# A change to a kernel

A Trainium2 kernel in raw Bass. Each change is traced through the code before it is run; then its result is given, and at the end why.

## The inputs

From the reference program:

~~~python
D_MODEL = 1024
BATCH = 1
SEQ = 256
DEPTH = 4
N_MIXERS = 3
N_FOX_LAYERS = (DEPTH + 2) // 3
N_HGRN_LAYERS = (DEPTH + 1) // 3
N_CONV_LAYERS = DEPTH // 3
FOX_HEADS = 16
FOX_HEAD_DIM = D_MODEL // FOX_HEADS
FOX_BLOCK = 128
FOX_IN_WIDTH = 3 * D_MODEL + FOX_HEADS
FORGET_BIAS_INIT = 1.0
HGRN_EXPAND = 128
HGRN_HEADS = D_MODEL // HGRN_EXPAND
HGRN_KEY_DIM = HGRN_EXPAND
HGRN_VAL_DIM = D_MODEL // HGRN_HEADS
HGRN_KEY_WIDTH = HGRN_HEADS * HGRN_KEY_DIM
HGRN_VAL_WIDTH = HGRN_HEADS * HGRN_VAL_DIM
HGRN_IN_WIDTH = 2 * HGRN_KEY_WIDTH + 2 * HGRN_VAL_WIDTH
HGRN_CHUNK = 64
CONV_WIDTH = 3
N_GROUPS = 4
EXPERTS_PER_GROUP = 8
N_EXPERTS = N_GROUPS * EXPERTS_PER_GROUP
TOP_K = 2
EXPERT_DIM = 256
DEEPNORM_ALPHA = (2 * DEPTH) ** 0.25
DEEPNORM_BETA = (8 * DEPTH) ** -0.25
LN_EPS = 1e-5
RMS_EPS = 1e-6
kernel_name = 'hybrid_fox_hgrn2_shortconv_hmoe_deepnorm'
_drawn_inputs = setup_inputs
def setup_inputs(seed: int = 0) -> dict:
    key = jax.random.key(seed)
    ks = jax.random.split(key, 22)
    d = D_MODEL
    return {
        'x': _normal(ks[0], (BATCH, SEQ, d), 1.0),
        'ln_mix_g': 1.0 + _normal(ks[1], (DEPTH, d), 0.02),
        'ln_mix_b': _normal(ks[2], (DEPTH, d), 0.02),
        'ln_ffn_g': 1.0 + _normal(ks[3], (DEPTH, d), 0.02),
        'ln_ffn_b': _normal(ks[4], (DEPTH, d), 0.02),
        'fox_w_in': _normal(ks[5], (N_FOX_LAYERS, d, FOX_IN_WIDTH), d ** -0.5),
        'fox_b_f': FORGET_BIAS_INIT + _normal(ks[6], (N_FOX_LAYERS, FOX_HEADS), 0.1),
        'fox_w_out': _normal(ks[7], (N_FOX_LAYERS, d, d), d ** -0.5 * DEEPNORM_BETA),
        'hgrn_w_in': _normal(ks[8], (N_HGRN_LAYERS, d, HGRN_IN_WIDTH), d ** -0.5),
        'hgrn_lb_logits': _normal(ks[9], (DEPTH, HGRN_KEY_WIDTH), 0.1),
        'hgrn_norm_g': 1.0 + _normal(ks[10], (N_HGRN_LAYERS, HGRN_VAL_DIM), 0.02),
        'hgrn_w_out': _normal(ks[11], (N_HGRN_LAYERS, HGRN_VAL_WIDTH, d), HGRN_VAL_WIDTH ** -0.5 * DEEPNORM_BETA),
        'conv_w_in': _normal(ks[12], (N_CONV_LAYERS, d, 3 * d), d ** -0.5),
        'conv_w': _normal(ks[13], (N_CONV_LAYERS, CONV_WIDTH, d), CONV_WIDTH ** -0.5),
        'conv_w_out': _normal(ks[14], (N_CONV_LAYERS, d, d), d ** -0.5 * DEEPNORM_BETA),
        'moe_w_group': _normal(ks[15], (DEPTH, d, N_GROUPS), d ** -0.5),
        'moe_b_group': _normal(ks[16], (DEPTH, N_GROUPS), 0.01),
        'moe_w_expert': _normal(ks[17], (DEPTH, d, N_EXPERTS), d ** -0.5),
        'moe_b_expert': _normal(ks[18], (DEPTH, N_EXPERTS), 0.01),
        'moe_w_gate': _normal(ks[19], (DEPTH, N_EXPERTS, d, EXPERT_DIM), d ** -0.5),
        'moe_w_up': _normal(ks[20], (DEPTH, N_EXPERTS, d, EXPERT_DIM), d ** -0.5),
        'moe_w_down': _normal(ks[21], (DEPTH, N_EXPERTS, EXPERT_DIM, d), EXPERT_DIM ** -0.5 * DEEPNORM_BETA),
    }
def setup_inputs(seed=0):
    import zlib
    import numpy as np
    out = dict(_drawn_inputs(seed))
    spreads = {}
    factors = {'fox_b_f': 3.877,
     'hgrn_lb_logits': 6.402,
     'hgrn_norm_g': 7.12,
     'moe_b_group': 8.0,
     'moe_b_expert': 8.0}
    for name, (base, spread) in spreads.items():
        noise = np.random.default_rng([zlib.crc32(name.encode()), seed]).standard_normal(out[name].shape)
        drawn = base * np.exp(spread * noise) if base else spread * noise
        out[name] = __import__('jax').numpy.asarray(drawn.astype(out[name].dtype))
    for name, factor in factors.items():
        out[name] = (out[name] * factor).astype(out[name].dtype)
    return out
~~~

## The kernel

This version passes the check below. Parts that the changes do not touch are left out, as marked.

~~~python
import math
from contextlib import ExitStack
import numpy as np
import concourse.bass as bass
from concourse import mybir
F32 = mybir.dt.float32
I32 = mybir.dt.int32
ACT = mybir.ActivationFunctionType
ALU = mybir.AluOpType
AX = mybir.AxisListType.X
P = 128
D = 1024
KD = D // P
T = 256
TC = T // P
DEPTH = 4
# ... lines 17 to 19 left out
NG, EG = 4, 8
NE = NG * EG
ED = 256
FC = ED // P
HB = 512
NH = D // HB
# ... lines 26 to 29 left out
W = P // QE
# ... lines 31 to 35 left out
UNIT = 4096
RING = 6
EARLY = 5
# ... lines 39 to 43 left out
KINDS = [layer % 3 for layer in range(DEPTH)]
# ... lines 45 to 55 left out
    e0, e1, e2, e3, e4, last = range(RING, SLOTS)
# ... lines 57 to 102 left out
MIXER_TABLES = CONST_AT["iota"][0]
SHARED = KD * T + MIXER_TABLES + KD * (NG + NE)
MOE_SCRATCH = UNIT - SHARED
EARLY_AT = 5072
# ... lines 107 to 110 left out
SOON = 6
PRODUCTS = ((1, "x", "A"), (2, "w", "V"), (6, "x", "A"), (5, "z", "A"), (4, "v", "V"), (7, "x", "A"), (3, "z", "V"))
JOINED = [(0, 0), (1, 1), (0, 1), (1, 0)]
OUT_BANKS = {1: 0, 2: 4, 6: 0, 5: 5, 3: 5, 7: 0, 4: 6}
# ... lines 115 to 120 stand in the diff
        self.no, self.bank, self.drains = {}, {}, {}
        self.of = {"A": 0, "V": 0}
        self.user, self.before = {}, {}
    def add(self, key, bank, drainers):
        self.no[key] = len(self.no) + 1
        self.bank[key], self.drains[key] = bank, []
        for d in drainers:
            self.of[d] += 1
            self.drains[key].append((d, self.of[d]))
        self.before[key] = self.user.get(bank)
        self.user[bank] = key
    def mark(self, name, banks):
        self.before[name] = [self.user[b] for b in banks if b in self.user]
def X_ORDER(j):
    return [(c, half) for half in range(2) for c in range(TC)] if j >= 0 and j % 2 else [(c, half) for c in range(TC) for half in range(2)]
def X_DRAINS(j, c, half):
    return "AV"[c] if j < 0 else ("AA", "VV")[c if j % 2 else half]
def plan():
    f = Fills()
    turn = [0]
    def rot(n, base=0):
        turn[0] += 1
        return base + turn[0] % n
    def transposed_x(j):
# ... lines 145 to 159 stand in the diff
            if p == 3:
                between()
            f.add((name, l, p), banks[at], drainer)
    transposed_x(-1)
    for l in range(DEPTH):
        kind = KINDS[l]
        if kind == 0:
            for name, drainer in (("q", "A"), ("k", "V")):
# ... lines 168 to 183 left out
        elif kind == 1:
# ... lines 185 to 210 left out
            for c in range(TC):
                f.add(("oT", l, c, 0), 6 - 3 * c, "A")
            f.add(("pv", l, h), 1, "V")
        else:
            seven("c", l)
            seven("h", l)
            for m, at in enumerate((1, 2, 3, 7)):
                f.add(("b", l, m), at, "V")
                if m == 0:
# ... lines 220 to 226 stand in the diff
            transposed_x(2 * l + 1)
    return f
FILLS = plan()
def build(nc, a, out):
    with ExitStack() as ctx:
        def sb(name, shape, dt=F32):
            return ctx.enter_context(nc.sbuf_tensor(name, shape, dt))
        def sem(name):
            return ctx.enter_context(nc.semaphore(name))
        ring = sb("ring", [P, RING, UNIT])
        x = sb("x", [P, TC, D])
        affine_t = sb("affine_t", [P, 2 * DEPTH, 2, KD])
        const = sb("const", [P, CONST.shape[1] - MIXER_TABLES])
        memory = sb("memory", [P, SHARED + EARLY_AT + EARLY * UNIT])
        work = memory[:, SHARED:]
        extra = work[:, O_AT + TC * D:]
        small = sb("small", [P, 512])
        b_router = sb("b_router", [P, DEPTH, NG + NE])
# ... lines 245 to 250 left out
        ident, ones, tri, strict = (table(n) for n in ("ident", "ones", "tri", "strict"))
        ln_eps = table("eps")
        causal, iota, rev, join = (table(n) for n in ("causal", "iota", "rev", "join"))
        def region(t, at, shape):
            n = int(np.prod(shape))
            v = t[:, at:at + n]
            if len(shape) == 1:
                return v
            names = "abcd"[:len(shape)]
            spec = f"p ({' '.join(names)}) -> p {' '.join(names)}"
            return v.rearrange(spec, **{k: s for k, s in zip(names[:-1], shape[:-1])})
        xT = region(memory, 0, [KD, T])
        w_router = region(memory, KD * T + MIXER_TABLES, [KD, NG + NE])
# ... lines 264 to 294 left out
        rows = {0: region(work, EARLY_AT + (EARLY - 1) * UNIT, [2, D]), 1: region(work, 8192, [2, D]), 2: region(work, 6400, [2, D])}
# ... lines 296 to 325 left out
        rank = region(scratch, 2816, [TC, NE])
# ... lines 327 to 335 left out
        lnv = region(small, 30, [TC])
        rstd = region(small, 32, [TC])
        nt = region(small, 34, [TC])
        nmr = region(small, 36, [TC])
        lg = region(small, 40, [TC, NG + NE])
        gm = region(small, 112, [TC])
        eq = region(small, 114, [TC, EG])
# ... lines 343 to 348 stand in the diff
        gsum = region(small, 228, [TC])
        den = region(small, 230, [TC])
        w1 = region(small, 232, [TC])
        w2 = region(small, 234, [TC])
        cmax = region(small, 236, [1])
        lb_in_sb = region(small, 240, [DEPTH, KD])
        lb_e = region(small, 272, [DEPTH, KD])
# ... lines 356 to 358 left out
        const_in, b_in, w_r_in, wf_in, taps_in, lb_in, cum_in, norm_in = (
            sem(n) for n in ("const_in", "b_in", "w_r_in", "wf_in", "taps_in", "lb_in", "cum_in", "norm_in"))
        x_in = [sem(f"x_in{c}") for c in range(TC)]
        affine_in, last_in, tables_in, spans_in, soon_in = (sem(n) for n in ("affine_in", "last_in", "tables_in", "spans_in", "soon_in"))
        unit_in = [sem(f"unit_in{s}") for s in range(SLOTS)]
        part_in, half_in = [sem(f"part_in{s}") for s in range(1, PARTS)], sem("half_in")
        unit_used, half_ready = sem("unit_used"), sem("half_ready")
        columns_used, columns_ready = sem("columns_used"), sem("columns_ready")
        pair_gathered, pair_ready = sem("pair_gathered"), sem("pair_ready")
        bank_filled = sem("bank_filled")
        drained_by = {"A": sem("drained_act"), "V": sem("drained_dve")}
        x_ready, z_ready = [sem(f"x_ready{c}") for c in range(TC)], sem("z_ready")
        nmr_ready, last_ready = sem("nmr_ready"), sem("last_ready")
        var_ready, seed_ready = sem("var_ready"), sem("seed_ready")
        ones_set = sem("ones_set")
        dve_step, act_step = sem("dve_step"), sem("act_step")
        lfz_ready, lfe_ready, lf_ready = sem("lfz_ready"), sem("lfe_ready"), sem("lf_ready")
# ... lines 376 to 382 stand in the diff
        sg_ready, qd_ready, kd_ready, ssq_ready, on_ready = (
            sem(n) for n in ("sg_ready", "qd_ready", "kd_ready", "ssq_ready", "on_ready"))
        ssqe_ready, rms_seed = sem("ssqe_ready"), sem("rms_seed")
        on_soon, pool_step = sem("on_soon"), sem("pool_step")
        odd_ready, level_picked = sem("odd_ready"), sem("level_picked")
        products_made, two_ready = sem("products_made"), sem("two_ready")
        pad_set, z_made = sem("pad_set"), sem("z_made")
        dge_ready, ege_ready, picked_ready, most_ready = (sem(n) for n in ("dge_ready", "ege_ready", "picked_ready", "most_ready"))
        rank_ready = sem("rank_ready")
        MOE = ("sel_ready", "gathered", "xw_ready", "silu_ready", "h_ready", "hT_filled", "hT_ready",
               "y0_ready", "y1_ready", "sel_made")
        first = {n: sem(f"{n}_1") for n in MOE}
        more = {n: sem(f"{n}_n") for n in MOE + ("combined", "shifted")}
        first["unit_used"], more["unit_used"] = unit_used, sem("unit_used_n")
        more_in = [sem(f"more_in{s}") for s in range(RING)]
        out_written = sem("out_written")
        def spare(sems):
            return FREE if sems is more else 0
        def filled(key):
            return bank_filled, FILLS.no[key]
        def drained(key, part=-1):
            engine, count = FILLS.drains[key][part]
            return drained_by[engine], count
        def nmr_count(j, c):
            return 3 * (j // 2) + (c + 1 if j % 2 == 0 else TC + 1)
        def bank(key, n=HB, at=0):
            return psum[:, FILLS.bank[key], at:at + n]
# ... lines 410 to 426 left out
        def more_path(eng, l, runs, body):
            eng.wait_ge(most_ready, l + 1)
            over = eng.value_load(most[0:1, l:l + 1], min_val=0, max_val=1)
# ... lines 430 to 434 left out
        def _(sp):
            def load(at, *unit):
                if unit == ("mix", 0, 0):
                    for s in range(PARTS):
                        cols = slice(s * UNIT // PARTS, (s + 1) * UNIT // PARTS)
                        sp.dma_start(slot(*unit)[:, cols], a["units"][at][:, cols]).then_inc(
                            part_in[s - 1] if s else unit_in[SLOT_OF[unit]], 16)
                elif unit[0] == "moe" and unit[2] == NQ * QU - 1:
                    at = PACKED + unit[1]
                    for j in range(FC):
                        cols = slice(j * UNIT // FC, (j + 1) * UNIT // FC)
                        sp.dma_start(slot(*unit)[:, cols], a["units"][at][:, cols]).then_inc(
                            half_in if j else unit_in[SLOT_OF[unit]], 16)
                else:
                    sp.dma_start(slot(*unit), a["units"][at]).then_inc(unit_in[SLOT_OF[unit]], 16)
            def mixer(l):
                for m in range(MIX_UNITS[KINDS[l]]):
                    if m >= RING:
                        sp.wait_ge(*mix_used(l, m - RING))
                    elif l:
                        before = [v for v in range(NQ * QU) if SLOT_OF["moe", l - 1, v] == SLOT_OF["mix", l, m]][-1]
                        sp.wait_ge(*moe_used(l - 1, before))
                    load(MIX_AT[l] + m, "mix", l, m)
                    if l and m == RING - 1:
                        sp.wait_ge(*moe_used(l - 1, NQ * QU - 1))
                        sp.dma_start(mixer_tables, a["const"][:, 0:MIXER_TABLES]).then_inc(tables_in, 16)
                        if KINDS[l] == 1:
                            sp.dma_start(tables, a["tables"]).then_inc(spans_in, 16)
# ... lines 463 to 469 stand in the diff
                elif s < RING:
                    sp.wait_ge(*mix_used(l, [m for m in range(MIX_UNITS[KINDS[l]]) if SLOT_OF["mix", l, m] == s][-1]))
                elif s == RING + {0: 4, 1: 1, 2: 1}[KINDS[l]] or KINDS[l] == 1 and s == RING + 2:
                    sp.wait_ge(*filled(("out", l, 5)))
                    sp.wait_ge(out_parts_ready, 4 * (l + 1))
                elif KINDS[l] == 1:
                    sp.wait_ge(*filled(("oT", l, TC - 1, 1)))
                elif KINDS[l] == 0 and s == RING + EARLY - 2:
                    sp.wait_ge(*filled(("v", l, 7)))
                elif KINDS[l] == 0 and s <= RING + 2:
                    sp.wait_ge(*filled(("O", l, HEADS // 2 - 1)))
                elif KINDS[l] == 2 and s == RING:
                    sp.wait_ge(*filled(("out", l, 4)))
                elif l:
                    sp.wait_ge(*moe_used(l - 1, NQ * QU - 1))
            def experts(l):
                for v in range(NQ * QU):
                    if v < SLOTS:
                        first_load(l, v)
                    else:
                        sp.wait_ge(*moe_used(l, v - SLOTS))
                    if v != SLOTS - 1:
                        load(MOE_AT[l] + v, "moe", l, v)
            def load_quad(l, q, u, to, into):
                sp.dma_start(to, a["units"][bass.ds(q * QU + (MOE_AT[l] + u), 1)].rearrange("n p c -> p (n c)")).then_inc(into, 16)
            def experts_more(l, runs):
                sp.wait_ge(unit_used, NQ * QU * (l + 1))
# ... lines 497 to 533 left out
            def step(ins):
                steps[0] += 1
                ins.then_inc(pool_step, 1)
                pool.wait_ge(pool_step, steps[0])
# ... lines 538 to 615 left out
        def _(pe):
# ... lines 617 to 619 left out
            def free(key):
                before = FILLS.before[key]
                for b in before if isinstance(before, list) else [before] if before else []:
                    for part in range(len(FILLS.drains[b])):
                        pe.wait_ge(*drained(b, part))
            def keep_busy(n, bank_no, blocks=HB // P):
                for _ in range(n):
                    nc.tensor.matmul(psum[:, bank_no, 0:blocks * P], ident, ident.unsqueeze(1).to_broadcast([P, blocks, P]), start=True, stop=True)
            def transposes(key, parts):
                free(key)
                for i, t in enumerate(parts):
                    last = nc.tensor.transpose(bank(key, P, i * P), t, ident)
                last.then_inc(bank_filled, 1)
            def x_transposes(j, c, half):
# ... lines 634 to 644 stand in the diff
                w = slot("mix", l, n).rearrange("p (s k c) -> p s k c", s=HB // P, k=KD)
                for m in range(2):
                    key = (name, l, m0 + m)
                    if between and m:
                        between()
                    free(key)
# ... lines 651 to 659 left out
                    last.then_inc(bank_filled, 1)
            def seven_products(l, n, name, sums, parts, between=None):
                left, right = (slot("mix", l, n + h).rearrange("p (k c) -> p k c", k=KD) for h in range(NH))
                low, high = slice(0, KD // 2), slice(KD // 2, KD)
# ... lines 664 to 670 left out
                for p, at, _ in PRODUCTS:
# ... lines 672 to 680 left out
                    tokens, weights = operands[p]
# ... lines 682 to 686 left out
                    last.then_inc(bank_filled, 1)
# ... lines 688 to 693 left out
            def late_residual(l, part):
                half, c = HALVES[part]
                pe.wait_ge(late_drained, 4 * l + part + 1)
                for i in range(4):
                    nc.tensor.matmul(psum[:, 4 + NH * c + half, i * P:(i + 1) * P], late_xT[KINDS[l]][:, 4 * half + i, c * P:(c + 1) * P], ident,
                                     start=False, stop=False, skip_group_check=True)
            def output_projection(l, lhs, lhs_wait, between=None):
                n = IN_UNITS[KINDS[l]]
                left, right = (slot("mix", l, n + h).rearrange("p (k c) -> p k c", k=KD) for h in range(NH))
# ... lines 703 to 717 stand in the diff
                if between:
                    between()
                free(("out", l, 2))
                product(2, lhs[:, high, 0:P], left[:, high], True)
                pe.wait_ge(sums_ready, sum_count + 2)
                pe.wait_ge(out_parts_ready, part_count + 2)
                free(("out", l, 6))
                product(6, sums[:, 1], parts[:, 1], False)
                free(("out", l, 5))
                product(5, sums[:, 0], parts[:, 0], True)
                free(("out", l, 3))
                pe.wait_ge(*landed("mix", l, n + 1))
                pe.wait_ge(sums_ready, sum_count + 4)
                product(3, sums[:, 3], right[:, high], False)
                free(("out", l, 7))
                pe.wait_ge(out_parts_ready, part_count + 3)
# ... lines 734 to 740 stand in the diff
                for m in range(2):
                    weights_unit(l, m, "q", 2 * m)
                key = ("fparts", l)
                free(key)
# ... lines 745 to 749 left out
                last.then_inc(bank_filled, 1)
# ... lines 751 to 753 left out
                pe.wait_ge(*drained(("fparts", l)))
                pe.wait_ge(tables_in, 16 * (l + 1))
                for c in range(TC):
                    last = nc.tensor.matmul(bank(key, HEADS, c * HEADS), f_parts[:, c * P:(c + 1) * P], join, start=True, stop=True)
                last.then_inc(bank_filled, 1)
# ... lines 759 to 762 left out
                pe.wait_ge(tables_in, 16 * (l + 1))
                nc.tensor.matmul(psum[0:HEADS, FILLS.bank[key], 0:T], lf[:, 0, :],
                                 mixer_tables[:, CONST_AT["tri"][0]:CONST_AT["ones"][1]], start=True, stop=False)
                nc.tensor.matmul(psum[0:HEADS, FILLS.bank[key], P:T], lf[:, 1, :], tri,
                                 start=False, stop=True).then_inc(bank_filled, 1)
# ... lines 768 to 915 left out
            def quad(sems, n, par, slots, ahead, last_quad, first_quad=False):
                pe.wait_ge(sems["h_ready"], n + FREE)
                for u in range(GU):
# ... lines 919 to 930 left out
                    for kk in range(KD // GU):
                        k = u * (KD // GU) + kk
                        for e in range(QE):
                            rows = slice(W * e, W * (e + 1))
# ... lines 935 to 956 left out
                def down(h):
# ... lines 958 to 961 left out
                    for j in range(FC):
                        for e in range(QE):
                            rows = slice(W * e, W * (e + 1))
# ... lines 965 to 976 left out
                def down_columns(b):
                    w = slots[GU + 1][0].rearrange("p (b j e c) -> p b e j c", b=2, e=QE, j=FC)
                    for j in range(FC):
                        for e in range(QE):
                            rows = slice(W * e, W * (e + 1))
# ... lines 982 to 1024 left out
            for c, half in X_ORDER(-1):
                x_transposes(-1, c, half)
            runs = 0
            for l in range(DEPTH):
                if KINDS[l] == 0:
                    attention(l, KINDS[:l].count(0))
                elif KINDS[l] == 1:
                    hgrn(l)
# ... lines 1033 to 1056 stand in the diff
                nc.tensor.matmul(bank(key, NE), strict, picked[:, 0, :], start=True, stop=True)
                nc.tensor.matmul(bank(key, 2 * NE, NE), ones, picked[:, 0, :].unsqueeze(1).to_broadcast([P, 2, NE]),
# ... lines 1059 to 1065 stand in the diff
                runs = more_path(pe, l, runs, experts_more)
                if l < DEPTH - 1:
                    free(("xT", 2 * l + 1, 0, 0))
                    keep_busy(3, FILLS.bank["xT", 2 * l + 1, 0, 0])
                    for c, half in X_ORDER(2 * l + 1):
                        x_transposes(2 * l + 1, c, half)
        @block.scalar
        def _(act):
            steps = [0]
            def step(ins):
                steps[0] += 1
                ins.then_inc(act_step, 1)
                act.wait_ge(act_step, steps[0])
            def drain(key, dst, src, func=ACT.Copy, **kw):
                act.wait_ge(*filled(key))
                nc.scalar.activation(dst, src, func, **kw).then_inc(drained_by["A"], 1)
            def scaled(j, k, dst, src):
                return nc.scalar.activation(dst, src, ACT.Identity, scale=affine_t[:, j, 0, k:k + 1], bias=affine_t[:, j, 1, k:k + 1])
            def x_drains(j, chunks):
                for c in chunks:
                    for half in range(2):
                        key = ("xT", j, c, half)
# ... lines 1088 to 1094 stand in the diff
                                if i % 2:
                                    ins.then_inc(drained_by["A"], 1)
            def o_drains(l, parts):
                for c, half in parts:
                    key = ("oT", l, c, half)
                    drain(key, oT[:, 4 * half:4 * half + 4, c * P:(c + 1) * P], bank(key).rearrange("p (k t) -> p k t", k=4))
            def seven_drains(name, l, to, products=(1, 6, 5, 7)):
                for p in products:
                    h, c = {1: (0, 0), 6: (1, 0), 5: (1, 1), 7: (0, 1)}[p]
                    drain((name, l, p), to[:, c, h * HB:(h + 1) * HB], bank((name, l, p)))
            def gate_blocks(name, l, to, func):
                for (h, c), p in zip(JOINED, (2, 4, 4, 3)):
                    act.wait_ge(*drained((name, l, p)))
# ... lines 1108 to 1113 left out
            def root(j, c):
                inverse_roots(mv[:, c, 1:2], lnv[:, c:c + 1], rstd[:, c:c + 1], var_ready, TC * j + c + 1, seed_ready, bias=ln_eps)
            def normalised(j, c, halves):
                act.wait_ge(nmr_ready, nmr_count(j, c))
                for h in halves:
# ... lines 1119 to 1131 stand in the diff
                if j < 2 * DEPTH - 1:
                    normalised(j, 0, range(NH))
                    x_drains(j, [0])
            def attention(l, j):
                for m in range(4):
# ... lines 1137 to 1142 left out
                    ins.then_inc(drained_by["A"], 1)
# ... lines 1144 to 1152 left out
                def weigh(h):
                    act.wait_ge(*drained(("S", l, h)))
# ... lines 1155 to 1163 left out
                for h in range(AHEAD, HEADS + LAG):
                    if h >= LAG and h % 2 == 0:
# ... lines 1166 to 1168 left out
                        drain(("PT", l, g), pT[:, g % 4, :], bank(("PT", l, g), 3 * P))
                    if h < HEADS:
                        weigh(h)
            def hgrn(l):
# ... lines 1173 to 1175 left out
                for h in range(NH):
# ... lines 1177 to 1179 left out
                    nc.scalar.activation(lbs[:, 0, cols], bank(key), ACT.Copy).then_inc(drained_by["A"], 1)
                for m in range(4):
                    drain(("q", l, m), qT[:, 2 * m:2 * m + 2, :], bank(("q", l, m)).rearrange("p (m t) -> p m t", m=2))
                for c in range(TC):
                    for half in range(2):
                        key = ("kT", l, c, half)
                        act.wait_ge(*filled(key))
                        heads, tokens = slice(4 * half, 4 * half + 4), slice(c * P, (c + 1) * P)
                        gates = bank(key).rearrange("p (k t) -> p k t", k=4)
                        nc.scalar.activation(fT[:, heads, tokens], gates, ACT.Copy)
                        nc.scalar.activation(kT[:, heads, tokens], gates, ACT.Copy, scale=-1.0, bias=1.0).then_inc(drained_by["A"], 1)
                        f = fg[:, c, half * HB:(half + 1) * HB]
                        nc.scalar.activation(f, f, ACT.Ln).then_inc(log_ready, 1)
                act.wait_ge(carried, l + 1)
                seven_drains("g", l, sg_sb)
                seven_drains("i", l, i_sb, [1])
                gate_blocks("g", l, sg_sb, ACT.Silu)
                seven_drains("i", l, i_sb, [6, 5, 7])
                nc.scalar.preload_act_table_set("natural_log_exp_and_others")
                for h in range(HH + 2):
                    if h < HH:
                        for c in range(TC):
                            key = ("E", l, h, c)
                            drain(key, qk[:, h % 2, c, 0:4, :], bank(key).rearrange("p (i t) -> p i t", i=4), ACT.Exp)
                        key = ("E", l, h, 2)
                        drain(key, qk[:, h % 2, :, CROSS, :], bank(key, T).rearrange("p (c t) -> p c t", c=TC), ACT.Exp)
                    if 1 <= h <= HH:
                        drain(("X", l, h - 1), scT[:, (h - 1) % 2, 2, :], bank(("X", l, h - 1), P))
# ... lines 1208 to 1233 left out
            def tokens(l, sems, n, par, half):
# ... lines 1235 to 1305 left out
        def _(dve):
            v = nc.vector
            steps = [0]
            def step(ins):
                steps[0] += 1
                ins.then_inc(dve_step, 1)
                dve.wait_ge(dve_step, steps[0])
            def over(t, n):
                return t.unsqueeze(len(t.shape)).to_broadcast([*t.shape, n])
            def x_drains(j, chunks):
                for c in chunks:
                    for half in range(2):
                        key = ("xT", j, c, half)
                        if j < 0:
                            dve.wait_ge(*filled(key))
                            v.tensor_copy(xT[:, 4 * half:4 * half + 4, P:T],
                                          bank(key).rearrange("p (k t) -> p k t", k=4)).then_inc(drained_by["V"], 1)
                            continue
                        if X_DRAINS(j, c, half) == "VV":
                            dve.wait_ge(*filled(key))
                            for k in range(4 * half, 4 * half + 4):
                                ins = v.tensor_scalar(xT[:, k, c * P:(c + 1) * P], bank(key, P, k % 4 * P), affine_t[:, j, 0, k:k + 1],
                                                      affine_t[:, j, 1, k:k + 1], ALU.mult, ALU.add)
                                if k % 2:
                                    ins.then_inc(drained_by["V"], 1)
# ... lines 1331 to 1333 left out
                v.tensor_copy(oT[:, 4:8, P:T], bank(key).rearrange("p (k t) -> p k t", k=4)).then_inc(drained_by["V"], 1)
# ... lines 1335 to 1339 left out
            def norm(j, lhs=None):
# ... lines 1341 to 1357 left out
                def normalised(c, halves=range(NH)):
                    for h in halves:
                        v.tensor_scalar(x[:, c, h * HB:(h + 1) * HB], z[c][h], mv[:, c, 0:1], rstd[:, c:c + 1],
                                        ALU.subtract, ALU.mult).then_inc(x_ready[c], 1)
# ... lines 1362 to 1378 left out
                elif j % 2:
# ... lines 1380 to 1384 left out
                    normalised(1)
                    if j < 2 * DEPTH - 1:
                        x_drains(j, [1])
                else:
                    l, sums = j // 2, out_sums[KINDS[j // 2]]
                    in_width = IN_UNITS[KINDS[l]]
                    later_sums(*token_sums(l, "out", lhs, sums))
# ... lines 1392 to 1397 stand in the diff
                    weight_sums(l, in_width, "out", out_parts[KINDS[l]], (4,))
                    added(l, 0, 1, 6)
                    added(l, 1, 1, 5)
                    added(l, 0, 1, 3)
                    step(v.bn_stats(stats[:, 0, 1, :], z[0][1]))
# ... lines 1403 to 1419 stand in the diff
                dve.wait_ge(*filled(("out", l, p)))
                ins = v.tensor_tensor(to, to, bank(("out", l, p)), ALU.add)
                if drains:
                    ins.then_inc(drained_by["V"], 1)
                    dve.wait_ge(*drained(("out", l, p)))
                else:
                    step(ins)
            def carry(l):
                if l:
                    dve.wait_ge(rows_in, 32 * l)
                for c in range(TC):
                    for half in range(2):
                        dve.wait_ge(*filled(("xT", 2 * l - 1, c, half)))
                if l:
                    dve.wait_ge(x_ready[0], 4 * l)
                    dve.wait_ge(x_ready[1], 4 * l)
                    g, b = (rows[KINDS[l]][:, i, :].unsqueeze(1).to_broadcast([P, TC, D]) for i in range(2))
                    step(v.scalar_tensor_tensor(out=x[:], in0=x[:], scalar=ALPHA, in1=g, op0=ALU.mult, op1=ALU.mult))
# ... lines 1438 to 1443 stand in the diff
                x11, x12, x21, x22 = (tokens[:, half, c * P:(c + 1) * P] for c in range(TC) for half in (low, high))
                s1, s2, s3, s4 = (sums[:, i] for i in range(4))
                v.tensor_tensor(s1, x21, x22, ALU.add).then_inc(sums_ready, 1)
# ... lines 1447 to 1450 left out
            def input_sums(l, sums):
                for c in range(TC):
                    for half in range(2):
                        dve.wait_ge(*drained(("xT", 2 * l - 1, c, half)))
# ... lines 1455 to 1458 left out
            def blocks(l, n):
                left, right = (slot("mix", l, n + h).rearrange("p (k c) -> p k c", k=KD) for h in range(NH))
# ... lines 1461 to 1489 left out
                    v.tensor_tensor(at(h, c), at(h, c), bank(key), ALU.add).then_inc(drained_by["V"], 1)
# ... lines 1491 to 1502 left out
                v.tensor_copy(f_parts, bank(key, T)).then_inc(drained_by["V"], 1)
# ... lines 1504 to 1523 left out
                v.tensor_scalar(cum[0:HEADS, 1, :], c16, -1.0, None, ALU.mult).then_inc(drained_by["V"], 1)
# ... lines 1525 to 1538 left out
                        v.tensor_copy(pT[:, g % 4, :], bank(key, 3 * P)).then_inc(drained_by["V"], 1)
# ... lines 1540 to 1543 left out
                        v.tensor_copy(oT[:, pair, :], bank(key, T)).then_inc(drained_by["V"], 1)
# ... lines 1545 to 1568 left out
            def hgrn(l):
# ... lines 1570 to 1609 left out
                for h in range(HH + 2):
# ... lines 1611 to 1635 left out
                    if 1 <= h <= HH:
# ... lines 1637 to 1643 left out
                        for i in range(1, NM):
# ... lines 1645 to 1648 left out
                            else:
                                ins.then_inc(drained_by["V"], TC)
                        dve.wait_ge(*drained(("sc", l, g, TC - 1)))
                        dve.wait_ge(*filled(("dg", l, g)))
                        v.copy_predicated(to, both(ident.bitcast(I32)), bank(("dg", l, g), T).rearrange("p (c t) -> p c t", c=TC)).then_inc(drained_by["V"], 1)
                    if h == HH + 1:
                        weight_sums(l, IN_UNITS[1], "out", out_parts[1], (1,))
                    if h >= 2:
# ... lines 1657 to 1661 left out
                        v.tensor_tensor(o_sb[:, :, cols], bank(key, T).rearrange("p (c v) -> p c v", c=TC),
                                        sg_sb[:, :, cols], ALU.mult).then_inc(drained_by["V"], 1)
                dve.wait_ge(*drained(key))
# ... lines 1665 to 1667 left out
                dve.wait_ge(ssqe_ready, 2)
                dve.wait_ge(rms_seed, 2)
                refine(y, val, tmp)
                for c in range(TC):
# ... lines 1672 to 1677 stand in the diff
                    for half in range(2):
                        dve.wait_ge(*drained(("oT", l, c, half)))
            def convolution(l):
                later = input_sums(l, conv_sums)
# ... lines 1682 to 1693 left out
                dve.wait_ge(*drained(("h", l, 2)))
# ... lines 1695 to 1697 left out
                dve.wait_ge(*drained(("h", l, 4)))
                gated(Z_ORDER[1:3])
                joined("h", l, hh_sb, [3])
                dve.wait_ge(*drained(("h", l, 3)))
# ... lines 1702 to 1706 left out
                for m in range(4):
                    two = slice(2 * m, 2 * m + 2)
                    for c in range(TC):
                        dve.wait_ge(*drained(("zT", l, c, m // 2)))
# ... lines 1711 to 1721 left out
                    v.tensor_tensor(yT[:, two, :], yT[:, two, :], bank(key).rearrange("p (m t) -> p m t", m=2),
                                    ALU.mult).then_inc(drained_by["V"], 1)
                weight_sums(l, IN_UNITS[2], "out", out_parts[2], (3,))
                dve.wait_ge(*drained(("b", l, 3)))
# ... lines 1726 to 1738 stand in the diff
                    ins = v.scalar_tensor_tensor(out=eq[:, c, 0:NG], in0=lg[:, c, 0:NG], scalar=gm[:, c:c + 1], in1=rev[:, 0:NG],
                                                 op0=ALU.is_equal, op1=ALU.mult)
                step(ins)
                step(v.tensor_reduce(vm, eq[:, :, 0:NG], AX, ALU.max))
                for c in range(TC):
                    ins = v.tensor_scalar(away[:, c, :], eq[:, c, 0:NG], vm[:, c:c + 1], -BIG, ALU.is_lt, ALU.mult)
# ... lines 1745 to 1756 left out
                v.tensor_tensor(dge[:, :, NG], best[:, :, 1], best[:, :, 0], ALU.subtract).then_inc(dge_ready, 1)
# ... lines 1758 to 1761 left out
                v.tensor_reduce(cmax, bank(key, NE, 2 * NE), AX, ALU.max).then_inc(drained_by["V"], 1)
# ... lines 1763 to 1862 left out
def packed_affine(inputs):
    rows = [[inputs[f"ln_{sub}_{name}"][l] for name in "gb"] for l in range(DEPTH) for sub in ("mix", "ffn")]
# ... lines 1865 to 1881 left out
~~~

## The check

Each version is built for the chip and then run in the instruction-level simulator with its race detector on. The run must end, and the outputs must be finite and agree with the reference within bounds. A version can fail by a data race, a semaphore race, a deadlock, NaN or inf, wrong values, a read of memory that it has not written, or a refusal by the build. The simulator fills memory that was never written with NaN and refuses most reads of bytes that still belong to an earlier tile.

## Change 1, to the kernel above

~~~diff
--- before.py
+++ after.py
@@ -115,6 +115,9 @@
 Z_ORDER = [(0, 0), (0, 1), (1, 1), (1, 0)]
 HALVES = [(half, c) for half in range(2) for c in range(TC)]
 SEVEN = [("v", 0), ("fg", 1), ("g", 1), ("i", 1), ("c", 2), ("h", 2), ("v", 3)]
+RAW_AFTER = {(0, 0): 2, (0, 1): 3, (1, 1): 7, (1, 0): 4}
+RAW_IN = {3: (0, 0), 7: (0, 1), 4: (1, 1)}
+RAW_BANKS = {(0, 0): 1, (0, 1): 2, (1, 1): 3, (1, 0): 0}
 SUMS = [("in", 0), ("out", 0), ("in", 1), ("out", 1), ("in", 2), ("out", 2), ("in", 3), ("out", 3)]
 class Fills:
     def __init__(self):
@@ -145,15 +148,16 @@
         for c, half in X_ORDER(j):
             f.add(("xT", j, c, half), rot(4), X_DRAINS(j, c, half))
     def out(l, between=lambda: None):
-        for p in (1, 2, 6, 5, 3, 7):
+        f.add(("gsum", l), 7, "V")
+        for p in (1, 2, 6, 5, 3, 7, 4):
+            if p in RAW_IN:
+                f.add(("xT", 2 * l, *RAW_IN[p]), RAW_BANKS[RAW_IN[p]], "A")
             f.add(("out", l, p), OUT_BANKS[p], "V")
             if p == 1:
                 between()
-        for half in range(2):
-            f.add(("xT", 2 * l, 0, half), 1 + half, X_DRAINS(2 * l, 0, half))
-        f.add(("out", l, 4), OUT_BANKS[4], "V")
-        for half in range(2):
-            f.add(("xT", 2 * l, 1, half), (3, 0)[half], X_DRAINS(2 * l, 1, half))
+        f.add(("xT", 2 * l, 1, 0), RAW_BANKS[1, 0], "V")
+        for c in range(TC):
+            f.add(("logits", l, c), 4 + c, "V")
     def seven(name, l, between=lambda: None):
         banks = {at: rot(8) for at in "xwzv"}
         for p, at, drainer in PRODUCTS:
@@ -220,7 +224,6 @@
                     for (half, c), to in zip(HALVES, (0, 4, 5, 6)):
                         f.add(("zT", l, c, half), to, "A")
         out(l, lambda: [f.add(("oT", l, c, 1), 2 + c, "AV"[c]) for c in range(TC)] if kind == 1 else None)
-        f.add(("logits", l), 1, "V")
         f.add(("rank", l), 2, "V")
         f.mark(("moe banks", l), range(4))
         if l < DEPTH - 1:
@@ -343,6 +346,8 @@
         best_at = region(small, 130, [TC, EG]).bitcast(mybir.dt.uint32)
         vm = region(small, 146, [TC])
         away = region(small, 148, [TC, NG])
+        router_sums = region(small, 40, [2, NG + NE])
+        router_rows = region(small, 240, [2, NG + NE])
         best = region(small, 156, [TC, EG])
         dge = region(small, 208, [TC, NG + 1])
         ege = region(small, 218, [TC, NG + 1])
@@ -376,7 +381,7 @@
         p_ready, rsum_ready, p_normal = sem("p_ready"), sem("rsum_ready"), sem("p_normal")
         sums_ready, parts_ready, gate_ready = sem("sums_ready"), sem("parts_ready"), sem("gate_ready")
         out_parts_ready = sem("out_parts_ready")
-        rows_in, carried = sem("rows_in"), sem("carried")
+        rows_in, carried, weighted = sem("rows_in"), sem("carried"), sem("weighted")
         late_scaled, late_filled, late_drained = sem("late_scaled"), sem("late_filled"), sem("late_drained")
         fg_ready, log_ready = sem("fg_ready"), sem("log_ready")
         lbx_ready, lbe_ready, diag_ready = sem("lbx_ready"), sem("lbe_ready"), sem("diag_ready")
@@ -463,7 +468,7 @@
             def first_load(l, v):
                 s = SLOT_OF["moe", l, v]
                 if s == SLOTS - 1:
-                    sp.wait_ge(*filled(("logits", l)))
+                    sp.wait_ge(*filled(("logits", l, TC - 1)))
                     sp.dma_start(slot("moe", l, v)[:, 0:KD * T], a["units"][MOE_AT[l] + v][:, 0:KD * T]).then_inc(soon_in, 16)
                     sp.wait_ge(*filled(("rank", l)))
                     sp.dma_start(slot("moe", l, v)[:, KD * T:], a["units"][MOE_AT[l] + v][:, KD * T:]).then_inc(unit_in[s], 16)
@@ -634,11 +639,14 @@
                 if j < 0:
                     pe.wait_ge(x_in[c], 16)
                 else:
-                    pe.wait_ge(x_ready[c], 2 * j + (2 if c and j % 2 == 0 else half + 1))
+                    if j % 2:
+                        pe.wait_ge(x_ready[c], 2 * j + half + 1)
+                    else:
+                        pe.wait_ge(*drained(("out", j // 2, RAW_AFTER[c, half])))
                 transposes(("xT", j, c, half), [x[:, c, (4 * half + i) * P:(4 * half + i + 1) * P] for i in range(4)])
             def wait_xT(j, c, k):
                 half, i = divmod(k, KD // 2)
-                if i % 2 == 0 and (j >= 0 or i == 0):
+                if i == 0 or i == 2 and j % 2 and j >= 0:
                     pe.wait_ge(*drained(("xT", j, c, half), i // 2))
             def weights_unit(l, n, name, m0, between=None):
                 pe.wait_ge(*landed("mix", l, n))
@@ -703,15 +711,20 @@
                 low, high = slice(0, KD // 2), slice(KD // 2, KD)
                 sums, parts = out_sums[KINDS[l]], out_parts[KINDS[l]]
                 part_count, sum_count = 4 * l, 4 * SUMS.index(("out", l))
-                def product(p, tokens, weights, begins, halfway=None):
+                def product(p, tokens, weights, begins):
                     for k in range(KD // 2):
-                        if halfway and k >= KD // 2 - 2:
-                            halfway(k - (KD // 2 - 2))
+                        if p in RAW_IN and k == KD // 4:
+                            x_transposes(2 * l, *RAW_IN[p])
                         if p in (1, 2):
                             lhs_wait(KD // 2 * (p - 1) + k)
                         last = nc.tensor.matmul(bank(("out", l, p)), tokens[:, k, :], weights[:, k, :],
                                                 start=(begins and k == 0), stop=(k == KD // 2 - 1), skip_group_check=True)
                     last.then_inc(bank_filled, 1)
+                pe.wait_ge(tables_in, 16 * (l + 1))
+                pe.wait_ge(weighted, 4 * (l + 1))
+                free(("gsum", l))
+                nc.tensor.matmul(bank(("gsum", l), 2 * (NG + NE)), ones, router_sums.rearrange("p i e -> p (i e)"),
+                                 start=True, stop=True).then_inc(bank_filled, 1)
                 pe.wait_ge(*landed("mix", l, n))
                 free(("out", l, 1))
                 product(1, lhs[:, low, 0:P], left[:, low], True)
@@ -734,7 +747,7 @@
                 product(7, sums[:, 2], right[:, low], False)
                 pe.wait_ge(out_parts_ready, part_count + 4)
                 free(("out", l, 4))
-                product(4, lhs[:, high, P:T], left[:, high], True, lambda half: x_transposes(2 * l, 0, half))
+                product(4, lhs[:, high, P:T], left[:, high], True)
             def o_transposes(l, c, half):
                 transposes(("oT", l, c, half), [o_sb[:, c, (4 * half + i) * P:(4 * half + i + 1) * P] for i in range(4)])
             def attention(l, j):
@@ -1033,24 +1046,25 @@
                 else:
                     convolution(l)
                 pe.wait_ge(w_r_in, 32 * (l + 1))
-                free(("logits", l))
-                free(("rank", l))
-                for c in range(TC):
-                    if c:
-                        free(("xT", 2 * l, c, 0))
-                        keep_busy(1, FILLS.bank["xT", 2 * l, c, 0])
-                        for half in range(2):
-                            x_transposes(2 * l, c, half)
-                        keep_busy(1, FILLS.bank["rank", l], 2)
-                    for k in (0, 1, 4, 5, 2, 3, 6, 7):
+                def logits(c, half):
+                    key = ("logits", l, c)
+                    for i in range(4):
+                        k = 4 * half + i
                         wait_xT(2 * l, c, k)
-                        last = nc.tensor.matmul(bank(("logits", l), NG + NE, c * 64), xT[:, k, c * P:(c + 1) * P],
-                                                w_router[:, k, :], start=(k == 0), stop=(k == KD - 1))
-                    if c == TC - 1:
+                        last = nc.tensor.matmul(bank(key, NG + NE), xT[:, k, c * P:(c + 1) * P], w_router[:, k, :],
+                                                start=(begun[c] == 0), stop=(begun[c] == KD - 1))
+                        begun[c] += 1
+                    if begun[c] == KD:
                         last.then_inc(bank_filled, 1)
-                        keep_busy(3, FILLS.bank["xT", 2 * l, 1, 0])
-                    else:
-                        keep_busy(2, FILLS.bank["rank", l])
+                begun = [0, 0]
+                free(("logits", l, 0))
+                logits(0, 0)
+                x_transposes(2 * l, 1, 0)
+                logits(0, 1)
+                free(("logits", l, 1))
+                logits(1, 1)
+                logits(1, 0)
+                keep_busy(3, RAW_BANKS[1, 0])
                 key = ("rank", l)
                 free(key)
                 pe.wait_ge(picked_ready, l + 1)
@@ -1059,7 +1073,9 @@
                                  start=True, stop=False)
                 nc.tensor.matmul(bank(key, NE, NE), strict, picked[:, 1, :], start=False, stop=False)
                 nc.tensor.matmul(bank(key, NE, 2 * NE), ones, picked[:, 1, :], start=False, stop=True).then_inc(bank_filled, 1)
-                keep_busy(1, FILLS.bank["logits", l])
+                keep_busy(1, RAW_BANKS[1, 0])
+                for c in range(TC):
+                    pe.wait_ge(x_ready[c], 4 * l + 2)
                 free(("moe banks", l))
                 pe.addr_align(256, offset=BRANCH_SLOT, max_nops=0)
                 experts(l)
@@ -1088,7 +1104,7 @@
                         if j < 0:
                             drain(key, xT[:, 4 * half:4 * half + 4, 0:P], bank(key).rearrange("p (k t) -> p k t", k=4))
                             continue
-                        if X_DRAINS(j, c, half) == "AA":
+                        if j % 2 and X_DRAINS(j, c, half) == "AA":
                             act.wait_ge(*filled(key))
                             for i in range(4):
                                 ins = scaled(j, 4 * half + i, xT[:, 4 * half + i, c * P:(c + 1) * P], bank(key, P, i * P))
@@ -1119,13 +1135,18 @@
                     to = x[:, c, h * HB:(h + 1) * HB]
                     nc.scalar.activation(to, psum[:, 4 + NH * c + h, :] if j % 2 else to, ACT.Identity,
                                          scale=rstd[:, c:c + 1], bias=nmr[:, c:c + 1]).then_inc(x_ready[c], 1)
+            def raw_drain(l, c, half):
+                key = ("xT", 2 * l, c, half)
+                drain(key, xT[:, 4 * half:4 * half + 4, c * P:(c + 1) * P], bank(key).rearrange("p (k t) -> p k t", k=4))
             def norm_in_turn(l):
+                raw_drain(l, 0, 0)
                 root(2 * l, 0)
+                raw_drain(l, 0, 1)
                 normalised(2 * l, 0, range(NH))
-                x_drains(2 * l, [0])
+                raw_drain(l, 1, 1)
                 root(2 * l, 1)
-                normalised(2 * l, 1, [0])
-                x_drains(2 * l, [1])
+                act.wait_ge(*filled(("xT", 2 * l, 1, 0)))
+                normalised(2 * l, 1, range(NH))
             def norm(j):
                 for c in range(TC):
                     root(j, c)
@@ -1392,6 +1413,7 @@
                     if KINDS[l] < 2:
                         weight_sums(l, in_width, "out", out_parts[KINDS[l]], (3,))
                     if KINDS[l] != 1:
+                        router_constants(l)
                         added(l, 0, 0, 1)
                     added(l, 0, 0, 2)
                     v.bn_stats(stats[:, 0, 0, :], z[0][0])
@@ -1403,17 +1425,42 @@
                     aggregate(0)
                     root(0)
                     shift(0)
+                    logit_rows(l, 0)
                     added(l, 1, 1, 7, False)
                     added(l, 1, 0, 7)
                     v.bn_stats(stats[:, 1, 1, :], z[1][1])
-                    x_drains(j, [0])
                     added(l, 1, 0, 4)
                     step(v.bn_stats(stats[:, 1, 0, :], z[1][0]))
                     aggregate(1)
+                    key = ("xT", j, 1, 0)
+                    dve.wait_ge(*filled(key))
+                    v.tensor_copy(xT[:, 0:4, P:T], bank(key).rearrange("p (k t) -> p k t", k=4)).then_inc(drained_by["V"], 1)
                     root(1)
                     shift(1)
-                    normalised(1, [1])
-                    x_drains(j, [1])
+                    logit_rows(l, 1)
+            def logit_rows(l, c):
+                dve.wait_ge(nmr_ready, nmr_count(2 * l, c))
+                step(v.scalar_tensor_tensor(out=lg[:, c, :], in0=router_rows[:, 0, :], scalar=nmr[:, c:c + 1], in1=router_rows[:, 1, :],
+                                            op0=ALU.mult, op1=ALU.add))
+            def router_weights(l):
+                dve.wait_ge(w_r_in, 32 * (l + 1))
+                dve.wait_ge(affine_in, 16)
+                by_shift = region(rows[KINDS[l]].rearrange("p g d -> p (g d)"), 0, [KD, NG + NE])
+                g, b = (over(affine_t[:, 2 * l, i, :], NG + NE) for i in range(2))
+                v.tensor_tensor(by_shift, w_router, b, ALU.mult).then_inc(weighted, 1)
+                dve.wait_ge(weighted, 4 * l + 1)
+                v.tensor_reduce(router_sums[:, 1, :], by_shift.rearrange("p k e -> p e k"), AX, ALU.add).then_inc(weighted, 1)
+                v.tensor_tensor(w_router, w_router, g, ALU.mult).then_inc(weighted, 1)
+                dve.wait_ge(weighted, 4 * l + 3)
+                v.tensor_reduce(router_sums[:, 0, :], w_router.rearrange("p k e -> p e k"), AX, ALU.add).then_inc(weighted, 1)
+            def router_constants(l):
+                if l == 0:
+                    dve.wait_ge(b_in, 32)
+                key = ("gsum", l)
+                dve.wait_ge(*filled(key))
+                v.tensor_copy(router_rows[:, 0, :], bank(key, NG + NE))
+                v.tensor_tensor(router_rows[:, 1, :], bank(key, NG + NE, NG + NE), b_router[:, l, :], ALU.add).then_inc(drained_by["V"], 1)
+                dve.wait_ge(*drained(key))
             def added(l, c, h, p, drains=True):
                 to = x[:, c, h * HB:(h + 1) * HB]
                 dve.wait_ge(carried, l + 1)
@@ -1438,6 +1485,8 @@
                     v.scalar_tensor_tensor(out=x[:], in0=b, scalar=ALPHA, in1=x[:], op0=ALU.mult, op1=ALU.add).then_inc(carried, 1)
                 else:
                     v.tensor_scalar(x[:], x[:], ALPHA, None, ALU.mult).then_inc(carried, 1)
+                dve.wait_ge(carried, l + 1)
+                router_weights(l)
             low, high = slice(0, KD // 2), slice(KD // 2, KD)
             def token_sums(l, of, tokens, sums):
                 count = 4 * SUMS.index((of, l))
@@ -1672,6 +1721,7 @@
                     o = o_sb[:, c, SOON * HK:].rearrange("p (h v) -> p h v", v=HK)
                     v.tensor_tensor(o, o, over(rms[:, c, late], HK), ALU.mult).then_inc(on_ready, 1)
                 weight_sums(l, IN_UNITS[1], "out", out_parts[1], (2,))
+                router_constants(l)
                 added(l, 0, 0, 1)
                 o_drains(l)
                 for c in range(TC):
@@ -1726,13 +1776,12 @@
             def grouped(t):
                 return t.rearrange("p c (g e) -> p c g e", g=NG)
             def router(l):
-                key = ("logits", l)
-                if l == 0:
-                    dve.wait_ge(b_in, 32)
                 v.memset(le[:, :, 0:1], -3.0 * BIG)
-                dve.wait_ge(*filled(key))
-                v.tensor_tensor(lg, bank(key, P).rearrange("p (c e) -> p c e", c=TC)[:, :, 0:NG + NE],
-                                b_router[:, l, :].unsqueeze(1).to_broadcast([P, TC, NG + NE]), ALU.add).then_inc(drained_by["V"], 1)
+                for c in range(TC):
+                    key = ("logits", l, c)
+                    dve.wait_ge(*filled(key))
+                    v.scalar_tensor_tensor(out=lg[:, c, :], in0=bank(key, NG + NE), scalar=rstd[:, c:c + 1], in1=lg[:, c, :],
+                                           op0=ALU.mult, op1=ALU.add).then_inc(drained_by["V"], 1)
                 dve.wait_ge(*drained(key))
                 step(v.tensor_reduce(gm, lg[:, :, 0:NG], AX, ALU.max))
                 for c in range(TC):
~~~

### Trace

1. The diff, in order.
- Constants: `RAW_AFTER`, `RAW_IN`, `RAW_BANKS` are new.
- `plan`: adds `gsum` (bank 7); moves the xT fills into products 3, 7, 4; puts xT (1,0) in bank 0; gives logits two fills, banks 4 and 5.
- `small`: `router_sums` covers columns 40..111, `router_rows` 240..311. A semaphore `weighted` is new.
- SP: the last slot's first part waits on `("logits", l, TC - 1)`.
- PE: even-j transposes wait for drained out products; xT is raw; `wait_xT` changes; a gsum matmul is added; transposes sit inside open products; the logits loop is rewritten; x_ready waits are added.
- ACT: `raw_drain`; both halves of chunk 1 are normalised here.
- DVE: `router_constants`, `logit_rows`, `router_weights` at the end of `carry`, one raw copy, and a new `router`.

2. Fill order against PE order. The plan gives gsum, 1, (oT), 2, 6, 5, xT00, 3, xT01, 7, xT11, 4, xT10, logits0, logits1, rank. On PE, `product(3)` issues xT00 at k = 2 of 0..3, before its `last.then_inc`. Products 7 and 4 do the same for xT01 and xT11. xT10 is filled between `logits(0, 0)` and `logits(0, 1)`, and neither logits fill comes before it. The `bank_filled` numbers match.

3. Drain order. ACT's drains of xT run 00, 01, 11, as in the plan. DVE's run gsum, 1, 2, 6, 5, 3, 7, 4, xT10, logits0, logits1. `added(l, 1, 1, 7, False)` does not increment and the following `added(l, 1, 0, 7)` does. The counts agree.

4. Are the transposed halves final? Half (0,0) takes products 1 and 2; (0,1) takes 6 then 3; (1,1) takes 5 then 7; (1,0) takes 7 then 4. `RAW_AFTER` names 2, 3, 7, 4. Each is the last addition, so every transpose reads a final z.

5. Does interrupting an accumulation group hurt it? The transposes go to banks 1, 2 and 3, while products 3, 7 and 4 are open in banks 5, 0 and 6. The Trainium skill's PSUM page makes a clear reach only the written bank and quadrants, so the open groups keep their bits. xT10 takes bank 0 after `free`, that is, after product 7's drain.

6. Deadlock in the tail, layer 0. PE in product 4 waits for out 7 drained. DVE gets there after `root(0)`, `shift(0)` and `logit_rows(l, 0)`. Its root needs ACT's seed, and from PE ACT only needs xT00, filled in product 3. `nmr_count(0, 0)` is 1, met by DVE's own shift. ACT's `raw_drain(l, 1, 1)` needs product 4's middle, by then reachable. DVE's wait for xT10 needs PE past `logits(0, 0)`, whose drain ACT made first. No cycle shows.

7. In-place normalisation against the transposes. ACT drains xT00 and xT01 before normalising chunk 0. It drains xT11 and waits for filled xT10 before chunk 1. Each `x_ready[c]` still gains 2 per norm, and PE waits for 4l + 2 before the experts. These accesses close.

8. The algebra. Logit = rstd * (z . gW) + nmr * sum(gW) + sum(bW) + bias. `router_sums` row 0 holds gW, row 1 bW. `by_shift` uses the unscaled `w_router`, which is multiplied by g afterwards, with `weighted` at 4l+1 and 4l+3 between. The final count 4l+4 is what PE waits for. `router` multiplies by rstd and adds `lg`. This is correct.

9. `router_sums` lies on `lg`: 40..111 are the same 72 columns. `logit_rows` writes them only after `router_constants` has waited for the filled gsum, so PE has read them. The layer before used `lg` on DVE, in the printed lines.

10. `router_rows` covers 240..311. `lb_in_sb` is 240..271 and `lb_e` 272..303. `router_constants(0)` writes these columns in layer 0, while the lower bound belongs to the HGRN layer, l = 1. Does anything order the `lb_in` DMA and its readers before this write? No changed line waits on `lb_in`. The load and the lb computation are in left-out lines. If the logits are loaded early and used in `hgrn(1)`, they are overwritten. This stays open, and it is a serious risk.

11. `by_shift` lies on `rows[KINDS[l]]`, columns 0..287 of it. Previously `carried` marked the end of every use of that buffer. Now `carry` increments `carried`, passes its own wait, and only then runs `router_weights`, which writes and reads `by_shift`. Who takes `carried` as permission to overwrite the rows? In ACT's `hgrn`: `act.wait_ge(carried, l + 1)` followed at once by `seven_drains("g", l, sg_sb)` and `seven_drains("i", l, i_sb, [1])`.

12. Values at l = 1. `rows[1]` is `region(work, 8192, [2, D])`, 2048 columns, exactly the size of a `[TC, D]` buffer such as `sg_sb` or `i_sb`. ACT never touches x in these drains, so the wait's evident purpose is that one of these targets lies on the rows. With `carried` at 2, ACT may write product 1's result to `sg_sb[:, 0, 0:512]` or `i_sb[:, 0, 0:512]`. DVE may at that moment be writing or reducing `by_shift` at work 8192..8479, the start of that area.

13. Is there another order? ACT also waits for `filled(("g", l, 1))`. Product 1 multiplies plain x by a plain weight block, so it needs no later sums of g. `weighted` is waited for by PE only at gsum, long afterwards. If `carry` runs on DVE before work that the earlier fg products need, the order would be implied. The call site and the offsets of `sg_sb` and `i_sb` are left out. An explicit `carried` wait on ACT would be redundant in that case, which speaks against it.

14. `w_r_in` is now waited for in `carry`, much earlier than before. The issuing line is left out. If it sat behind mixer progress this would hang; the printed `mixer(l)` does not show it. `w_router` lies in the last slot, whose second half waits for the filled rank, so its scaled copy is not overwritten early. `ones` is covered by `tables_in`.

15. Legality: each new DVE operation has one PSUM input at most, and the scalars are [P, 1] fp32. The gsum output is 72 columns. All of this is allowed.

16. Weighing. The tail's PE, ACT and DVE order and the arithmetic hold. Two reuses are not closed: `by_shift` used after `carried` has released the rows, and `router_rows` on the lower-bound columns. The first would be an unordered pair between ACT and DVE in layer 1; the second would be unordered against a DMA or would give wrong values. The forecast is a data race, with uncertainty left because buffer offsets and call sites are not printed.

Verdict before the run: it fails with a data race (chance of passing: 36 in 100).

### Result

The version failed with a data race.

~~~text
RaceCondition: Single-core race (core 0)
WRITE(memory) without proper synchronization with prior op READ(memory) which is DVE instruction #287, but this WRITE is only synchronized with DVE instructions through #285.
Prior Instruction I-9011 : DVE TensorReduce wait:S[weighted]>=5 out=[dt.float32@small_set+76:[[512, 128], [1, 36]]] in=[dt.float32@memory_set+11312:[[28672, 128], [1, 36], [36, 8]]] op=AluOpType.add axis=AxisListType.X  update:S[weighted]++1
Current Instruction I-7455 : ACT Activation wait:S[bank_filled]>=99 out=[dt.float32@memory_set+11312:[[28672, 128], [1, 512]]] in=[dt.float32@psum_set+3072:[[4096, 128], [1, 512]], 0, 1, 0] func=ActivationFunctionType.Copy  update:S[drained_act]++1
~~~

## Trying a fix

Steps 11 and 12 found it: the DVE TensorReduce waiting `weighted`>=5 reads `by_shift` at memory 11312, where ACT's 512-column Copy, `bank_filled`>=99, writes `sg_sb` or `i_sb`. ACT is synchronized only through DVE #285. `carried` must come after that reduce, which covers every waiter.

~~~diff
--- before.py
+++ after.py
@@ -722,5 +722,5 @@
                     last.then_inc(bank_filled, 1)
                 pe.wait_ge(tables_in, 16 * (l + 1))
-                pe.wait_ge(weighted, 4 * (l + 1))
+                pe.wait_ge(weighted, 3 * (l + 1))
                 free(("gsum", l))
                 nc.tensor.matmul(bank(("gsum", l), 2 * (NG + NE)), ones, router_sums.rearrange("p i e -> p (i e)"),
@@ -1449,8 +1449,9 @@
                 g, b = (over(affine_t[:, 2 * l, i, :], NG + NE) for i in range(2))
                 v.tensor_tensor(by_shift, w_router, b, ALU.mult).then_inc(weighted, 1)
-                dve.wait_ge(weighted, 4 * l + 1)
-                v.tensor_reduce(router_sums[:, 1, :], by_shift.rearrange("p k e -> p e k"), AX, ALU.add).then_inc(weighted, 1)
+                dve.wait_ge(weighted, 3 * l + 1)
+                v.tensor_reduce(router_sums[:, 1, :], by_shift.rearrange("p k e -> p e k"), AX, ALU.add).then_inc(carried, 1)
                 v.tensor_tensor(w_router, w_router, g, ALU.mult).then_inc(weighted, 1)
-                dve.wait_ge(weighted, 4 * l + 3)
+                dve.wait_ge(carried, l + 1)
+                dve.wait_ge(weighted, 3 * l + 2)
                 v.tensor_reduce(router_sums[:, 0, :], w_router.rearrange("p k e -> p e k"), AX, ALU.add).then_inc(weighted, 1)
             def router_constants(l):
@@ -1483,8 +1484,7 @@
                     g, b = (rows[KINDS[l]][:, i, :].unsqueeze(1).to_broadcast([P, TC, D]) for i in range(2))
                     step(v.scalar_tensor_tensor(out=x[:], in0=x[:], scalar=ALPHA, in1=g, op0=ALU.mult, op1=ALU.mult))
-                    v.scalar_tensor_tensor(out=x[:], in0=b, scalar=ALPHA, in1=x[:], op0=ALU.mult, op1=ALU.add).then_inc(carried, 1)
+                    step(v.scalar_tensor_tensor(out=x[:], in0=b, scalar=ALPHA, in1=x[:], op0=ALU.mult, op1=ALU.add))
                 else:
-                    v.tensor_scalar(x[:], x[:], ALPHA, None, ALU.mult).then_inc(carried, 1)
-                dve.wait_ge(carried, l + 1)
+                    step(v.tensor_scalar(x[:], x[:], ALPHA, None, ALU.mult))
                 router_weights(l)
             low, high = slice(0, KD // 2), slice(KD // 2, KD)
~~~

`carried` now rises once per layer, with the last read of `by_shift`, and `step` orders the x update before it. `weighted` rises three times per layer, and PE's count follows. New risk: a left-out wait for `carried` standing ahead of the `w_r_in` load would deadlock. The lower-bound columns under `router_rows` could still give wrong values, and a left-out race may have been hidden. A pass is more likely than not. Chance of passing: 76 in 100.

The patched version passed the check.

The run confirms that no race remains under the check, though it was not run on a chip. The patch cures the fault. It gives up the overlap of `carried` waiters with the first two `router_weights` operations and the `w_r_in` wait before them. "`carried` must come after that reduce" is too strong: a `weighted` wait in ACT's `hgrn` could order it too. The `sg_sb` or `i_sb` target is inferred, since their offsets are left out.

## Why change 1 failed

The rule, from the message: ACT's write must be ordered after DVE's last read of the borrowed columns. Before the change, the printed `carry` touched the rows only up to the instruction that increments `carried`, so the same ACT wait in `hgrn` sufficed. The Trainium skill's architecture page calls unsynchronised concurrent access a real hazard between independent engines, so a chip could get a wrong bias sum or a clobbered product of the input projection (not run).

The trace in hindsight. The forecast was right. Steps 11 and 12 decided it, and both hold. Step 12 inferred the overlap from the size of the rows and the wait's purpose, since the offsets of `sg_sb` and `i_sb` are left out; step 13 likewise argued from the wait being otherwise redundant. The message confirms the shared start. Step 10's doubt about `router_rows` on `lb_in_sb` and `lb_e`, which step 16 repeats, and step 14's about `w_r_in`, rested on left-out lines. The patched version keeps the `router_rows` columns and the `w_r_in` wait in `router_weights`, and passes, so neither is a fault under this check. Step 16's hedge on unprinted offsets is settled for the pair in the message.

To carry over. When a change borrows a buffer after the instruction that signals its release, find every engine that waits on that signal before overwriting the buffer, and check that its wait, or another order, covers the last borrowed read or write.
